# A change to a kernel

A Trainium2 kernel in Tile. Each change is traced through the code before it is run; then its result is given, and at the end why.

## The inputs

From the reference program:

~~~python
D_MODEL = 2048
BATCH = 1
SEQ = 512
DEPTH = 1
DEC_BATCH = 8
DEC_SEQ = 4
PAST_LEN = 2048
PAGE_SIZE = 128
HEAD_DIM = 64
D_CONV = D_MODEL // 2
N_HEADS = (D_MODEL // 2) // HEAD_DIM
D_ATTN = N_HEADS * HEAD_DIM
D_MIX = D_CONV + D_ATTN
CONV_A_WIDTH = 31
DIL_PATTERNS = ((128, 1), (512, 4), (2048, 16))
WIN_MAX = max(w for w, _ in DIL_PATTERNS)
ROPE_THETA = 10000.0
D_FF = 5632
FFN_CONV_WIDTH = 3
EPS = 1e-6
NEG_INF = -1e30
kernel_name = 'hymba_conformer_dilated_convffn_step'
_drawn_inputs = setup_inputs
def setup_inputs(seed: int = 0) -> dict:
    key = jax.random.key(seed)
    ks = jax.random.split(key, 26)
    def nrm(k, shape, s):
        return jax.random.normal(k, shape, jnp.float32) * s
    wb = min(WIN_MAX, PAST_LEN)
    L = DEPTH
    return {
        'x_prompt': nrm(ks[0], (BATCH, SEQ, D_MODEL), 1.0),
        'x_sample': nrm(ks[1], (DEC_BATCH, DEC_SEQ, D_MODEL), 1.0),
        'cache_win_k': nrm(ks[2], (L, DEC_BATCH, wb, N_HEADS, HEAD_DIM), 1.0),
        'cache_win_v': nrm(ks[3], (L, DEC_BATCH, wb, N_HEADS, HEAD_DIM), 1.0),
        'state_conv_a': nrm(ks[4], (L, DEC_BATCH, CONV_A_WIDTH - 1, D_CONV), 0.5),
        'state_ffn_conv': nrm(ks[5], (L, DEC_BATCH, FFN_CONV_WIDTH - 1, 2 * D_FF), 0.5),
        'c_prompt': nrm(ks[6], (BATCH, D_MODEL), 1.0),
        'c_sample': nrm(ks[7], (DEC_BATCH, D_MODEL), 1.0),
        'norm_mix_g': 1.0 + nrm(ks[8], (L, D_MODEL), 0.02),
        'norm_ffn_g': 1.0 + nrm(ks[9], (L, D_MODEL), 0.02),
        'w_ada': nrm(ks[10], (L, D_MODEL, 6 * D_MODEL), 0.5 * D_MODEL ** -0.5),
        'b_ada': nrm(ks[11], (L, 6 * D_MODEL), 0.02),
        'w_in': nrm(ks[12], (L, D_MODEL, 2 * D_CONV + 3 * D_ATTN), D_MODEL ** -0.5),
        'conv_a_w': nrm(ks[13], (L, CONV_A_WIDTH, D_CONV), CONV_A_WIDTH ** -0.5),
        'conv_a_b': nrm(ks[14], (L, D_CONV), 0.02),
        'ln_a_g': 1.0 + nrm(ks[15], (L, D_CONV), 0.02),
        'ln_a_b': nrm(ks[16], (L, D_CONV), 0.02),
        'q_norm_g': 1.0 + nrm(ks[17], (L, HEAD_DIM), 0.02),
        'k_norm_g': 1.0 + nrm(ks[18], (L, HEAD_DIM), 0.02),
        'w_out': nrm(ks[19], (L, D_MIX, D_MODEL), D_MIX ** -0.5),
        'w_up': nrm(ks[20], (L, D_MODEL, 2 * D_FF), D_MODEL ** -0.5),
        'ffn_conv_w': nrm(ks[21], (L, FFN_CONV_WIDTH, 2 * D_FF), FFN_CONV_WIDTH ** -0.5),
        'ffn_conv_b': nrm(ks[22], (L, 2 * D_FF), 0.02),
        'w_down': nrm(ks[23], (L, D_FF, D_MODEL), D_FF ** -0.5),
    }
def setup_inputs(seed=0):
    import zlib
    import numpy as np
    out = dict(_drawn_inputs(seed))
    spreads = {}
    factors = {'norm_mix_g': 2.77,
     'norm_ffn_g': 2.921,
     'conv_a_b': 8.0,
     'ln_a_g': 8.0,
     'ln_a_b': 8.0,
     'q_norm_g': 8.0,
     'k_norm_g': 2.839,
     'ffn_conv_b': 8.0}
    for name, (base, spread) in spreads.items():
        noise = np.random.default_rng([zlib.crc32(name.encode()), seed]).standard_normal(out[name].shape)
        drawn = base * np.exp(spread * noise) if base else spread * noise
        out[name] = __import__('jax').numpy.asarray(drawn.astype(out[name].dtype))
    for name, factor in factors.items():
        out[name] = (out[name] * factor).astype(out[name].dtype)
    return out
~~~

## The kernel

This version passes the check below. Parts that the changes do not touch are left out, as marked.

~~~python
from collections import deque
from contextlib import ExitStack
from functools import partial
from itertools import chain
import numpy as np
import concourse.bass as bass
import concourse.tile as tile
from concourse import mybir
F32 = mybir.dt.float32
F32R = mybir.dt.float32r
AF = mybir.ActivationFunctionType
ALU = mybir.AluOpType
AX = mybir.AxisListType
PSUM = bass.MemoryType.PSUM
P = 128
D = 2048
KT = D // P
SEQ = 512
DB = 8
DT = 4
HALF = 272
HP = 256
HS = 16
N_HEADS = 16
HD = 64
NP = N_HEADS // 2
DC = 1024
CT = DC // P
W_CONV = 31
D_FF = 5632
FT = D_FF // P
UT = 2 * FT
PAST = 2048
EPS = 1e-6
NEG = -1e30
PATTERNS = ((128, 1), (512, 4), (2048, 16))
NOLD = 896
NKEY = NOLD + DB * DT
USEG = 2 + SEQ
UW = USEG + DB * (2 + DT)
UN = UW - 2
CHUNK = 4
NCHUNK = FT // CHUNK
RAW_W = 3
RAW_S = 4
W_BUFS = 5
T_BUFS = 4
QKR = 4
XB = 1
RATE = 2.4
FRATE = 4
TAPS = 3
SIDE2 = 4
PLAN = "h1 a2 h2 a3 h3 a4 h4 a5 h5 a6 a7 h6 m s q7 n v7"
RAW_G = 12
Q = 8
YM = 2
NFIRST = 8
FIRST = ((0, 1), (1, 1), (2, 2), (4, 2), (6, 2), (8, 2), (10, 2), (12, 2), (14, 2))
ADA_STAGES = ([(k, 16 + k, n) for k, n in FIRST] + [(32, 36, 4), (40, 44, 4)] +
              [(48 + k, 64 + k, 4) for k in (0, 4, 8, 12)] + [(80, 84, 4), (88, 92, 4)])
VISITS = ([(f % CHUNK, max(0, f + 1 - CHUNK), min(f + 1, CHUNK)) for f in range(FT)] +
          [(g, FT - CHUNK + g + 1, CHUNK - 1 - g) for g in range(CHUNK - 1)])
D2D = (PAST - DT) * DC // 8
OFF_IDENT, OFF_ONES, OFF_BLK = 0, 128, 256
OFF_HMASK = 384
C_SMALL = 392
C_ROPE = 2 * 2 * HALF
C_PM = 4 * P
C_SM = NKEY
def sample_positions():
    pos = np.arange(PAST)
    keep = (pos >= PAST - 512) | (pos % 16 < DT)
    return pos[keep]
def log_mult(delta):
    m = np.zeros(delta.shape, np.int64)
    for window, dil in PATTERNS:
        m += (delta >= 0) & (delta <= window) & (delta % dil == 0)
    return np.where(m > 0, 8.0 * np.log(np.maximum(m, 1)), NEG).astype(np.float32)
def token_positions():
    s = np.tile(PAST + np.arange(DT), DB // 2)
    return np.concatenate([np.arange(256), s, np.arange(256, 512), s])
def constants():
# ... lines 84 to 93 left out
    rope = np.concatenate([np.tile(cos, (4, 1)), np.tile(np.concatenate([-sin, sin]), (2, 1))], axis=1)
# ... lines 95 to 103 left out
def build(ctx, tc, A):
    nc = tc.nc
    def pool(name, bufs=1, space=None, side=None, to=ctx):
        kw = {"name": name, "bufs": bufs}
        if space is not None:
            kw["space"] = space
        if side is not None:
            kw["side"] = side
        return to.enter_context(tc.tile_pool(**kw))
    pers = pool("pers")
    wp = pool("wp")
    hx = ctx.enter_context(ExitStack())
# ... lines 116 to 120 left out
    def f32(p, shape, name, **kw):
        return p.tile(shape, F32, name=name, **kw)
    def main_ps():
        return ps_main.tile([P, 2, 512], F32, name="acc")
    def halves(t):
        return t[:, :, 0:HALF]
    def pv(t):
        return t[:, :, 0:HP]
    def sv(t):
        return t[:, :, HP:HALF]
    def sv4(t):
        return t[:, :, HP:HALF].rearrange("p c (b t) -> p c b t", t=DT)
    def strided(view, dims):
        return bass.AP(view.tensor, view.offset, [list(view.ap[0])] + dims)
    def per_batch(ap):
        return ap.rearrange("p (c b o) -> p c b o", c=2, o=1).broadcast_to([P, 2, DB // 2, DT])
# ... lines 137 to 155 left out
    modT = f32(pers, [P, 96, 9], "modT")
    SH1, SC1, G1, SH2, SC2, G2 = (16 * i for i in range(6))
    silc = cin
    silu_ins = nc.scalar.activation(silc, cin, AF.Silu).ins
    def raw_tile():
        return rs.tile([P, 1024], F32, name="raw_s", bufs=RAW_S)
    def load_w(src):
        raw = wp.tile([P, 1024], F32, name="raw_w", bufs=RAW_W)
        ins = nc.sync.dma_start(raw, src).ins
        return raw.rearrange("p (u a m) -> p u a m", u=2, m=P), ins
    def split_w(r3):
        hi = wp.tile([P, 4, P], F32R, name="whi", bufs=3)
        lo = wp.tile([P, 4, P], F32R, name="wlo", bufs=3)
        pace[0] = split(hi, lo, r3)
        return hi, lo
    def mm3(out, whi, wlo, xhi, xlo, start, stop):
        prods = ((whi, xhi), (whi, xlo), (wlo, xhi))
        for i, (w, x) in enumerate(prods):
            for c in range(2):
                nc.tensor.matmul(out[:, c, 0:HALF], lhsT=w, rhs=x[:, c, :],
                                 start=start and i == 0, stop=stop and i == 2)
    def mm_unit(out, src, xhi, xlo, k0, start, stop):
        raw, ins = load_w(src)
        for u in range(2):
            hi, lo = split_w(raw[:, u])
            tick(TAPS)
            for a in range(4):
                k = 4 * u + a
                mm3(out, hi[:, a, :], lo[:, a, :], xhi[:, k0 + k], xlo[:, k0 + k],
                    start and k == 0, stop and k == 7)
        return ins
    def mm_pair_unit(outs, src, xhi, xlo, k0, start, stop):
        raw, _ = load_w(src)
        for u in range(2):
            hi, lo = split_w(raw[:, u])
            for a in range(4):
                k = 2 * u + a // 2
                mm3(outs[a % 2], hi[:, a, :], lo[:, a, :], xhi[:, k0 + k], xlo[:, k0 + k],
                    start and k == 0, stop and k == 3)
    def run(*gens):
        for g in gens:
            for _ in g:
                pass
# ... lines 199 to 203 left out
    def tick(n):
        credit[0] = min(credit[0] + n, len(background))
        while credit[0] >= 1:
            credit[0] -= 1
            with tc.issue_after(pace[0]):
                background.popleft()()
    def interleave(main, side, rate):
        due = 0.0
        for n, _ in enumerate(main):
            if n % 2:
                next(pend[0], None)
            due += rate
            while due >= 1.0:
                due -= 1.0
                next(side, None)
    def ada_loads(s, get):
        n = ADA_STAGES[s][2]
        for i in range(KT * n // 4):
            t = get()
            nc.sync.dma_start(t, A[f"w_ada{s}"][i])
            yield t
    def ada_stage(psp, tmp, s, loaded=None, banks=None):
        t_a, t_b, n = ADA_STAGES[s]
        groups, w = min(4, 2 * n), P * max(1, n // 2)
        per = 1024 // (groups * w)
        ps = banks[0] if banks is not None else psp.tile([P, 512], F32, name="x", bufs=XB)
        loaded = loaded or ada_loads(s, raw_tile)
        for i in range(KT // per):
            t = next(loaded)
            for k in range(per):
                kt = per * i + k
                for j in range(groups):
                    c = w * (groups * k + j)
                    nc.tensor.matmul(ps[32 * j:32 * j + 9, 0:w], lhsT=silc[:, kt, :], rhs=t[:, c:c + w],
                                     start=kt == 0, stop=kt == KT - 1)
            yield
        st = tmp.tile([P, 256], F32, name="ast", bufs=1)
        nc.gpsimd.memset(st[:, 0:w], 0.0)
        for j in range(groups):
            copy = nc.scalar.copy if j % 2 else nc.vector.tensor_copy
            copy(st[32 * j:32 * j + 9, 0:w], ps[32 * j:32 * j + 9, 0:w])
        pt = banks[1] if banks is not None else psp.tile([P, 512], F32, name="m")
        ns, nj = w // P, groups // 2
        for q in range(ns):
            nc.tensor.transpose(pt[:, q * P:(q + 1) * P], st[:, q * P:(q + 1) * P], ident)
        pt_v = pt[:, 0:w].rearrange("p (s j x) -> p j s x", s=ns, x=32)
        for u, t0 in enumerate((t_a, t_b)):
            nc.vector.tensor_tensor(
                modT[:, t0:t0 + n, :].rearrange("p (j s) r -> p j s r", j=nj),
                pt_v[:, nj * u:nj * u + nj, :, 0:9],
                b_ada[:, t0:t0 + n].rearrange("p (j s o) -> p j s o", j=nj, o=1).broadcast_to([P, nj, ns, 9]),
                op=ALU.add)
    def scale_fold(base, gains, k0, n):
        m = modT[:, base + k0:base + k0 + n, :]
        nc.vector.scalar_tensor_tensor(
            m, m, 1.0, gains[:, k0:k0 + n].rearrange("p (k o) -> p k o", o=1).broadcast_to([P, n, 9]),
            op0=ALU.add, op1=ALU.mult)
    def wtile(tmp):
        return tmp.tile([P, 2, HALF], F32, name="w", bufs=W_BUFS)
    def newton(dst, r, v, tmp, add, mul):
        a = wtile(tmp)
        nc.vector.scalar_tensor_tensor(a, v, add, r, op0=ALU.add, op1=ALU.mult)
        nc.vector.scalar_tensor_tensor(a, a, mul, r, op0=ALU.mult, op1=ALU.mult)
        nc.vector.scalar_tensor_tensor(dst, a, 1.5, r, op0=ALU.add, op1=ALU.mult)
    def rstd_from(ps, n, tmp, dst):
        r = wtile(tmp)
        nc.scalar.activation(r, halves(ps), AF.Ln, bias=eps_t[:, 0:1], scale=1.0 / n)
        nc.scalar.activation(r, r, AF.Exp, scale=-0.5)
        newton(dst, r, halves(ps), tmp, n * EPS, -0.5 / n)
    def sumsq(acc, src, tmp, first):
        if first:
            nc.scalar.activation(acc, src, AF.Square)
        else:
            sq = wtile(tmp)
            nc.scalar.activation(sq, src, AF.Square)
            nc.vector.tensor_tensor(acc, acc, sq, op=ALU.add)
    def ones_sum(ps, w, src, start=True, stop=True):
        for c in range(2):
            nc.tensor.matmul(ps[:, c, 0:HALF], lhsT=w, rhs=src[:, c, :], start=start, stop=stop)
    def modulated(xk, rstd, sc, sh, hi, lo, xn):
        nc.vector.tensor_tensor(xn, xk, rstd, op=ALU.mult)
        nc.scalar.activation(pv(xn), pv(xn), AF.Identity, bias=modT[:, sh, 0:1], scale=modT[:, sc, 0:1])
        nc.vector.tensor_tensor(sv4(xn), sv4(xn), per_batch(modT[:, sc, 1:9]), op=ALU.mult)
        nc.vector.tensor_tensor(sv4(xn), sv4(xn), per_batch(modT[:, sh, 1:9]), op=ALU.add)
        if hi is None:
            return
        nc.scalar.copy(hi, xn)
        nc.vector.tensor_tensor(lo, xn, hi.bitcast(F32), op=ALU.subtract)
    def gated_add(dst, ps, gate, tmp):
        nc.vector.scalar_tensor_tensor(pv(dst), pv(ps), modT[:, gate, 0:1], pv(dst),
                                       op0=ALU.mult, op1=ALU.add)
        t = tmp.tile([P, 2, HS], F32, name="tg", bufs=2)
        nc.vector.tensor_tensor(t.rearrange("p c (b t) -> p c b t", t=DT), sv4(ps),
                                per_batch(modT[:, gate, 1:9]), op=ALU.mult)
        nc.vector.tensor_tensor(sv(dst), sv(dst), t, op=ALU.add)
    def split(hi, lo, src):
        nc.scalar.copy(hi, src)
        return nc.vector.tensor_tensor(lo, src, hi.bitcast(F32), op=ALU.subtract).ins
    def hl_tiles():
        return (hlp.tile([P, KT, 2, HALF], F32R, name="hhi"), hlp.tile([P, KT, 2, HALF], F32R, name="hlo"))
    def half_tile():
        return halfp.tile([P, 8, 2, HALF], F32, name="half")
    mid = ctx.enter_context(ExitStack())
    psm = pool("psm", bufs=4 - XB, space=PSUM, to=mid)
    with tc.issue_after(silu_ins):
        nc.scalar.preload_act_table_set("natural_log_exp_and_others")
    b1 = mid.enter_context(ExitStack())
    rs = pool("rs", to=b1)
    wk = pool("wk", bufs=4, to=b1)
    w_in = A["w_in"]
    rope = f32(wk, [P, 2, 2, HALF], "rope", bufs=1)
# ... lines 315 to 321 left out
    def qkr_tile():
        return wk.tile([P, 2, HALF], F32, name="qkr", bufs=QKR)
# ... lines 324 to 335 left out
        ins = nc.scalar.activation(sq, xh[k // 8][:, k % 8], AF.Square).ins
# ... lines 337 to 339 left out
    with tc.issue_after(ins):
        nc.scalar.dma_start(rope, A["c_rope"])
        nc.scalar.dma_start(pm, A["c_pm"])
    def first_tile(t, blocks, k0, n):
        ps = main_ps()
        for a, (hi, lo) in enumerate(blocks):
            mm3(ps, hi, lo, xhi_k(k0 + a), xlo_k(k0 + a), a == 0, a == n - 1)
        if k0 == 0:
            nc.scalar.copy(part[:, t], halves(ps))
        else:
            nc.vector.tensor_tensor(part[:, t], halves(ps), part[:, t], op=ALU.add)
    def xhi_k(k):
        return hhi[:, k]
    def xlo_k(k):
        return hlo[:, k]
    def first_tiles(s, k0, n):
        for g in range(n):
            raw, _ = load_w(A[f"w_in0_{s}"][g])
            for u in range(2):
                hi, lo = split_w(raw[:, u])
                for j in range(4 // n):
                    first_tile((8 // n) * g + (4 // n) * u + j,
                               [(hi[:, n * j + a, :], lo[:, n * j + a, :]) for a in range(n)], k0, n)
                yield
# ... lines 364 to 374 left out
    def qk_tile(src, n, dst_new, hp):
# ... lines 376 to 383 left out
        for c in range(2):
            s_ps = psm.tile([P, 512], F32, name="m")
# ... lines 386 to 388 left out
        nc.scalar.activation(r, r, AF.Exp, scale=-0.5)
# ... lines 390 to 400 left out
    def attn_prompt(hp, qr, kr, vt):
        rows = [slice(HD * par, HD * par + HD) for par in range(2)]
        for qi in range(4):
            n = P * (qi + 1)
            shared = qi < 2
            def m_tile():
                return psm.tile([P, 512], F32, name="m")
            def t_tile():
                return wk.tile([P, 512], F32, name="t2k", bufs=T_BUFS)
# ... lines 410 to 421 left out
            for par, s_ps in enumerate(sps):
                p = both[:, 256 * par:256 * par + 256] if shared else t_tile()
                st = wk.tile([P, 3], F32, name="st", bufs=8)
# ... lines 425 to 456 left out
    def project(t):
        if t < 4:
            return part[:, t]
        ps = main_ps()
        mm_unit(ps, w_in[t, 0], hhi, hlo, 0, True, False)
        yield
        mm_unit(ps, w_in[t, 1], hhi, hlo, 8, False, True)
        src = wtile(wk)
        nc.scalar.copy(src, halves(ps))
        yield
        return src
    early = {}
    def q_part(hp):
        src = yield from project(3 * hp)
        early[hp] = qk_tile(src, 0, qs, hp)
    def qk_pair(hp):
        if hp not in early:
            yield from q_part(hp)
        qr = early.pop(hp)
        src = yield from project(3 * hp + 1)
        kr = qk_tile(src, 1, kn, hp)
        nc.scalar.dma_start(A["o_k_p"][hp], pv(kr))
        early[hp] = qr, kr
        heads_qk.add(hp)
    def v_part(hp):
# ... lines 482 to 485 left out
        vt = wk.tile([P, 4, P], F32, name="vt", bufs=1)
        t_ps = psm.tile([P, 512], F32, name="m")
# ... lines 488 to 494 left out
    def qkv(hp):
        return chain(qk_pair(hp), v_part(hp))
    def finish_attention():
        yield from pend[0]
    def ada_rest(stages, psp, tmp):
        for s in stages:
            yield from ada_stage(psp, tmp, s)
    def gate_tile(ps_g):
        sig = wtile(wk)
        sig_ins = nc.scalar.activation(sig, halves(ps_g), AF.Sigmoid).ins
        with tc.issue_after(sig_ins):
            nc.scalar.preload_act_table_set("natural_log_exp_and_others")
        return sig
    def conv_tile(i, ps_v, sig, g_p=None, g_s=None):
        if g_p is None:
            g_p = r2p.tile([P, 30 + SEQ], F32, name="g_p", bufs=2)
            g_s = r2p.tile([P, DB, 30 + DT], F32, name="g_s", bufs=2)
# ... lines 512 to 518 left out
        def win(j):
            return g_p[:, j:j + SEQ].rearrange("p (c n) -> p c n", c=2)
        def tap(j):
            nc.vector.scalar_tensor_tensor(pa, win(j), cw[:, i, j:j + 1], pa, op0=ALU.mult, op1=ALU.add)
        def sample(c):
            pr = wk.tile([P, 4, DT, W_CONV + 1], F32, name="t2k", bufs=T_BUFS)
            win_s = strided(g_s[:, 4 * c:4 * c + 4, :], [[30 + DT, 4], [1, DT], [1, W_CONV]])
            taps = cw[:, i, 0:W_CONV].rearrange("p (a o j) -> p a o j", a=1, o=1).broadcast_to([P, 4, DT, W_CONV])
            nc.vector.tensor_tensor(pr[:, :, :, 0:W_CONV], win_s, taps, op=ALU.mult)
            nc.vector.tensor_reduce(sv4(acc)[:, c], pr[:, :, :, 0:W_CONV], axis=AX.X, op=ALU.add)
            if c:
                nc.vector.tensor_scalar(sv(acc), sv(acc), cw[:, i, W_CONV:W_CONV + 1], None, op0=ALU.add)
                nc.scalar.dma_start(A["o_ca_s"][i], g_s)
        nc.scalar.activation(pa, win(0), AF.Identity, bias=cw[:, i, W_CONV:W_CONV + 1], scale=cw[:, i, 0:1])
        nc.scalar.dma_start(A["o_ca_p"][i], g_p[:, SEQ:])
        background.extend(partial(sample, c) for c in range(2))
        background.extend(partial(tap, j) for j in range(1, W_CONV))
        if i:
            background.append(lambda: nc.gpsimd.tensor_tensor(asum, acc, asum if i > 1 else mixA[:, 0], op=ALU.add))
    def conv_group(i):
        sig = None
        for t in (1, 0):
            ps = main_ps()
            for h in range(2):
                mm_unit(ps, w_in[24 + 2 * i + t, h], hhi, hlo, 8 * h, h == 0, h == 1)
                if h and t:
                    sig = gate_tile(ps)
                elif h:
                    conv_tile(i, ps, sig)
                yield
    hk = NOLD // 2
    def attn_sample(j):
        while not {2 * j, 2 * j + 1} <= heads_qk:
            yield
        qb = r2p.tile([P, DB, 2, 32], F32, name="qb")
# ... lines 554 to 561 left out
        p = r2p.tile([P, NKEY], F32, name="p")
        st = wk.tile([P, 6], F32, name="sst", bufs=2)
        for h in range(2):
            w = hk + 32 * h
            s_ps = psm.tile([P, 512], F32, name="x", bufs=XB)
# ... lines 567 to 587 left out
        nc.scalar.activation(p, p, AF.Exp, bias=st[:, 3:4], scale=0.125, accum_out=st[:, 4:5])
# ... lines 589 to 591 left out
        o_ps = psm.tile([P, 512], F32, name="x", bufs=XB)
        for kt in range(8):
            w = P if kt < 7 else 32
            if kt == 4:
                while not {2 * j, 2 * j + 1} <= heads:
                    yield
                vnew = r2p.tile([DB * DT, 1, 256], F32, name="vnew")
                t_ps = psm.tile([P, 512], F32, name="m")
# ... lines 600 to 602 left out
            if kt % 4 == 0:
                t_ps = psm.tile([P, 512], F32, name="m")
# ... lines 605 to 607 left out
                pT = wk.tile([P, 512], F32, name="t2k", bufs=T_BUFS)
# ... lines 609 to 626 left out
        om = wk.tile([P, 8, HD], F32, name="t2k", bufs=T_BUFS)
        nc.vector.tensor_tensor(om, o_ps.rearrange("p (h d) -> p h d", d=HD),
                                hmask.rearrange("p (h o) -> p h o", o=1).broadcast_to([P, 8, HD]), op=ALU.mult)
        od = wk.tile([P, HD], F32, name="t2k", bufs=T_BUFS)
        nc.vector.tensor_reduce(od, om.rearrange("p h d -> p d h"), axis=AX.X, op=ALU.add)
        t_ps = psm.tile([P, 512], F32, name="m")
        nc.tensor.transpose(t_ps[0:HD, 0:P], od, ident)
        src = t_ps[0:HD, 0:P].rearrange("p (c b n r t) -> p c b n r t", c=2, n=2, r=2, t=DT)
# ... lines 635 to 651 left out
    def stages(a, b):
        return ada_rest(range(len(FIRST) + a, len(FIRST) + b), psm, wk)
    side = chain(stages(0, 2), attn_sample(0), stages(2, 4), attn_sample(1), stages(4, 6), attn_sample(2),
                 stages(6, 7), attn_sample(3))
    ln = {}
    def ln_mean():
        tick(len(background))
        ps = main_ps()
        ones_sum(ps, ones, asum)
        ln["mean"] = wtile(wk)
        nc.scalar.activation(ln["mean"], halves(ps), AF.Copy, scale=-1.0 / DC)
        yield
    def ln_var():
        ps = main_ps()
        for i in range(CT):
            nc.vector.tensor_tensor(mixA[:, i], mixA[:, i], ln["mean"], op=ALU.add)
            sq = wtile(wk)
            nc.scalar.activation(sq, mixA[:, i], AF.Square)
            ones_sum(ps, ones, sq, start=i == 0, stop=i == CT - 1)
        ln["rstd"] = wtile(wk)
        rstd_from(ps, DC, wk, ln["rstd"])
        yield
    def ln_apply():
        for i in range(CT):
            nc.vector.tensor_tensor(mixA[:, i], mixA[:, i], ln["rstd"], op=ALU.mult)
            ins = nc.scalar.activation(mixA[:, i], mixA[:, i], AF.Silu, bias=cw[:, i, W_CONV + 2:W_CONV + 3],
                                       scale=cw[:, i, W_CONV + 1:W_CONV + 2]).ins
        with tc.issue_after(ins):
            nc.scalar.preload_act_table_set("natural_log_exp_and_others")
        yield
# ... lines 682 to 687 left out
    x2 = [half_tile()]
    nc.scalar.dma_start(x2[0], A["xT"][:, 0:8])
    def gated(m, ps, tmp):
        gated_add(x2[m // 8][:, m % 8], ps, G1 + m, tmp)
    def first_pair(h, tmp):
        pss = [main_ps(), main_ps()]
        for q in range(2):
            mm_pair_unit(pss, A["w_out0"][2 * h + q], mhi, mlo, 8 * h + 4 * q, q == 0, q == 1)
            yield
        for j in range(2):
            gated(j, pss[j], tmp)
    def conv_half():
        yield from first_pair(0, wk)
        for m in range(2, 8):
            ps = main_ps()
            mm_unit(ps, A["w_out"][m, 0], mhi, mlo, 0, True, True)
            gated(m, ps, wk)
            yield
    side = chain(finish_attention(), side)
# ... lines 707 to 723 left out
    ssum2 = op.tile([P, 2, HALF], F32, name="ssum", bufs=1)
    def finished(m):
        nc.scalar.dma_start(A["o_y"][m], x2[m // 8][:, m % 8])
    def rest():
        yield from first_pair(1, op)
        for m in range(2):
            finished(m)
            sumsq(ssum2, x2[0][:, m], op, m == 0)
        for m in range(2, KT):
            ps = main_ps()
            for h in range(1 if m < 8 else 0, 2):
                yield mm_unit(ps, A["w_out"][m, h], mhi, mlo, 8 * h, h == 0 or m < 8, h == 1)
            gated(m, ps, op)
            finished(m)
            if m < KT - 1:
                sumsq(ssum2, x2[m // 8][:, m % 8], op, False)
    last_ada = len(FIRST) + 7
    raw_g = deque()
    loads = ada_loads(last_ada, lambda: og.tile([P, 1024], F32, name="raw_g"))
    def loaded():
        while True:
            yield raw_g.popleft()
    ada = ada_stage(psf, op, last_ada, loaded(), [psf.tile([P, 512], F32, name="b") for _ in range(2)])
    for i, ins in enumerate(rest()):
        if ins is not None and i >= 6:
            if i >= 18:
                next(ada)
            with tc.issue_after(ins):
                t = next(loads, None)
            if t is not None:
                raw_g.append(t)
    for _ in range(5):
        next(ada)
    sq = wtile(op)
    nc.scalar.activation(sq, x2[1][:, 7], AF.Square)
    ps = main_ps()
    ones_sum(ps, ones, ssum2, True, False)
    ones_sum(ps, ones, sq, False, True)
    rstd2 = op.tile([P, 2, HALF], F32, name="ssum", bufs=1)
    rstd_from(ps, D, op, rstd2)
    run(ada)
    o2.close()
    hs.close()
    fs = ctx.enter_context(ExitStack())
    hf = pool("hf", to=fs)
    def operand(name, *dims):
        return [hf.tile([P, *dims, Q, HALF], F32R, name=name + n) for n in ("hi", "lo")]
    B1, B2 = operand("b1", 2), operand("b2", 2)
    T1, T2, T3 = operand("t1"), operand("t2"), operand("t3")
    B11, B21, B22, T4 = ([t[:, i] for t in b] for b, i in ((B1, 0), (B2, 0), (B2, 1), (B1, 1)))
    def normalized(h, j, n):
        x = x2[h][:, j:j + n]
        v = x.rearrange("p k c n -> p k (c n)")
        r = rstd2.rearrange("p (o c) n -> p o (c n)", o=1).broadcast_to([P, n, 2 * HALF])
        nc.vector.tensor_tensor(v, v, r, op=ALU.mult)
        k = 8 * h + j
        for c in range(2):
            xs = x[:, :, c, HP:HALF].rearrange("p k (b t) -> p k b t", t=DT)
            for base, alu in ((SC2, ALU.mult), (SH2, ALU.add)):
                m = modT[:, base + k:base + k + n, 1 + 4 * c:5 + 4 * c].rearrange("p k (b o) -> p k b o", o=1)
                nc.vector.tensor_tensor(xs, xs, m.broadcast_to([P, n, DB // 2, DT]), op=alu)
        for i in range(n):
            nc.scalar.activation(pv(x[:, i]), pv(x[:, i]), AF.Identity, bias=modT[:, SH2 + k + i, 0:1],
                                 scale=modT[:, SC2 + k + i, 0:1])
    def blocks(h, j, n):
        src = x2[h][:, j:j + n].rearrange("p k c n -> p c k n")
        hi, lo = (b[:, :, j:j + n] for b in (B1, B2)[h])
        return split(hi, lo, src)
    def combine(j, n):
        b11, b12, b21, b22 = (x2[h][:, j:j + n, c] for h in range(2) for c in range(2))
        nc.vector.tensor_tensor(b11, b12, b11, op=ALU.subtract)
        yield
        split(T1[0][:, j:j + n], T1[1][:, j:j + n], b11)
        yield
        nc.vector.tensor_tensor(b12, b22, b12, op=ALU.subtract)
        yield
        split(T3[0][:, j:j + n], T3[1][:, j:j + n], b12)
        yield
        nc.vector.tensor_tensor(b22, b22, b11, op=ALU.subtract)
        yield
        split(T2[0][:, j:j + n], T2[1][:, j:j + n], b22)
        yield
        nc.vector.tensor_tensor(b21, b21, b22, op=ALU.subtract)
        yield
    copies = [(n, b, i) for n in "kv" for b in range(DB) for i in range(8)]
    def shift_cache(ins, n=1):
        for _ in range(n):
            if copies:
                name, b, i = copies.pop(0)
                with tc.issue_after(ins):
                    nc.sync.dma_start(
                        A[f"o_{name}_s"][b, i * D2D:(i + 1) * D2D].rearrange("(p f) -> p f", p=P),
                        A[f"cache_{name}"][b, DT * DC + i * D2D:DT * DC + (i + 1) * D2D].rearrange("(p f) -> p f", p=P))
    def bank():
        return psf.tile([P, 512], F32, name="b")
    def mm1(out, whi, wlo, xhi, xlo, start, stop):
        for i, (w, x) in enumerate(((whi, xhi), (whi, xlo), (wlo, xhi))):
            nc.tensor.matmul(out[:, 0:HALF], lhsT=w, rhs=x, start=start and i == 0, stop=stop and i == 2,
                             skip_group_check=True)
    def direct(f, outs, before):
        for h in range(2):
            raws = [load_w(A["w_up"][t, h]) for t in (f, FT + f)]
            shift_cache(raws[1][1])
            for u in range(2):
                before(h, u)
                ws = [split_w(raw[:, u]) for raw, _ in raws]
                for a in range(4):
                    k = 4 * u + a
                    for out, (hi, lo) in zip(outs, ws):
                        for c in range(2):
                            mm1(out[c], hi[:, a], lo[:, a], *(b[:, c, k] for b in (B1, B2)[h]),
                                h == 0 and k == 0, h == 1 and k == 7)
    todo = deque((h, j) for h in range(2) for j in range(0, 8, 2))
    for _ in range(2):
        normalized(*todo.popleft(), 2)
    def plain(h, u):
        for j in (4 * u, 4 * u + 2):
            ins = blocks(h, j, 2)
            if todo:
                with tc.issue_after(ins):
                    normalized(*todo.popleft(), 2)
    first = [main_ps(), main_ps()]
    direct(0, [[t[:, c] for c in range(2)] for t in first], plain)
    o1.close()
    fe = pool("fe", to=fs)
    fw = f32(fe, [P, UT, 4], "fw")
    nc.scalar.dma_start(fw, A["ffn_conv"])
    nraw = [0]
    def load_u(src):
        nraw[0] += 1
        if nraw[0] % 5 in (2, 4):
            raw = fe.tile([P, 1024], F32, name="raw_x", bufs=2)
            ins = nc.sync.dma_start(raw, src).ins
            return raw.rearrange("p (u a m) -> p u a m", u=2, m=P), ins
        return load_w(src)
    us = [f32(fe, [P, UW], n, bufs=1) for n in ("usg", "usv")]
    for t in us:
        nc.gpsimd.memset(t[:, 0:2], 0.0)
    def segments(t):
        return t[:, USEG:].rearrange("p (b w) -> p b w", w=2 + DT)
    def open_us(st_in, j):
        for i, t in enumerate(us):
            nc.scalar.copy(segments(t)[:, :, 0:2], st_in[:, 2 * j + i])
    def place(us, c, op, ps, t=None):
        prompt = us[:, 2 + HP * c:2 + HP * (c + 1)]
        sample = us[:, USEG:].rearrange("p (c b w) -> p c b w", c=2, w=2 + DT)[:, c, :, 2:]
        op(prompt, ps[:, 0:HP], t and t[:, 0:HP])
        op(sample, ps[:, HP:HALF].rearrange("p (b t) -> p b t", t=DT),
           t and t[:, HP:HALF].rearrange("p (b t) -> p b t", t=DT))
    def plus(out, ps, t):
        nc.vector.tensor_tensor(out, ps, t, op=ALU.add)
    def copied(out, ps, t):
        nc.scalar.copy(out, ps)
    def state_tile(c):
        st_in = fe.tile([P, 2 * CHUNK, DB, 2], F32, name="st_in", bufs=2)
        nc.scalar.dma_start(st_in, A["state_f"][c])
        return st_in
    def placed(outs, st_in, j):
        open_us(st_in, j)
        for t, out in zip(us, outs):
            for c in range(2):
                place(t, c, copied, out[c])
    st_in = state_tile(0)
    placed([[t[:, c] for c in range(2)] for t in first], st_in, 0)
    second = [[bank(), bank()] for _ in range(2)]
    sums = chain(combine(0, 4), combine(4, 4))
    def while_sums(h, u):
        for _ in range(4):
            next(sums, None)
    direct(1, second, while_sums)
    run(sums)
    for j in (0, 4):
        split(T4[0][:, j:j + 4], T4[1][:, j:j + 4], x2[1][:, j:j + 4, 0])
    hx.close()
    fp = pool("fp", to=fs, side="right")
    def product(out, w, b, start, stop):
        for u in range(2):
            hi, lo = split_w(w[:, u])
            for a in range(4):
                k = 4 * u + a
                mm1(out, hi[:, a], lo[:, a], b[0][:, k], b[1][:, k], start and k == 0, stop and k == 7)
    def part_tile(name, bufs=1):
        return fe.tile([P, HALF], F32, name=name, bufs=bufs)
    def up_weights(f):
        g0, _ = load_u(A["w_up"][f, 0])
        v0, _ = load_u(A["w_up"][FT + f, 0])
        v1, ins = load_u(A["w_up"][FT + f, 1])
        shift_cache(ins)
        s1 = fe.tile([P, 2, 4, P], F32, name="sum", bufs=1)
        nc.vector.tensor_tensor(s1, v0, v1, op=ALU.add)
        nc.vector.tensor_tensor(v0, g0, v0, op=ALU.subtract)
        return g0, v0, v1, s1
    def up_mm(f, b1, b2, b3):
        a11, s3, a22, s1 = weights.pop(f)
        usg, usv = us
        a12, ins = load_u(A["w_up"][f, 1])
        shift_cache(ins)
        product(b1, a11, B11, True, True)
        p1 = part_tile("p1", 2)
        nc.scalar.copy(p1, b1[:, 0:HALF])
        nc.vector.tensor_tensor(a11, s1, a11, op=ALU.subtract)
        product(b2, a12, B21, True, True)
        nc.vector.tensor_tensor(a12, a12, a11, op=ALU.subtract)
        place(usg, 0, plus, b2, p1)
        product(b1, a11, T2, False, True)
        u2 = part_tile("u2")
        nc.scalar.copy(u2, b1[:, 0:HALF])
        product(b3, s1, T1, True, True)
        p5 = fp.tile([P, HALF], F32, name="p5", bufs=1)
        nc.scalar.copy(p5, b3[:, 0:HALF])
        product(b1, s3, T3, False, True)
        u3 = part_tile("u3")
        nc.scalar.copy(u3, b1[:, 0:HALF])
        place(usv, 1, plus, p5, u3)
        product(b3, a12, B22, False, True)
        place(usg, 1, plus, b3, u2)
        product(b1, a22, T4, False, True)
        place(usv, 0, copied, b1)
    def up_conv(m, us, tails, slot):
        nc.gpsimd.tensor_copy(tails[:, slot, 0, :], us[:, SEQ:SEQ + 2])
        nc.gpsimd.tensor_copy(tails[:, slot, 1:9, :], segments(us)[:, :, DT:DT + 2])
        acc = fp.tile([P, UN], F32, name="ca", bufs=2)
        nc.scalar.activation(acc, us[:, 0:UN], AF.Identity, bias=fw[:, m, 3:4], scale=fw[:, m, 0:1])
        for j in (1, 2):
            nc.vector.scalar_tensor_tensor(acc, us[:, j:j + UN], fw[:, m, j:j + 1], acc, op0=ALU.mult, op1=ALU.add)
        return acc
    acts = {}
    def gated_act(f):
        j = f % CHUNK
        gt = up_conv(f, us[0], tails[0], 2 * j)
        vl = up_conv(FT + f, us[1], tails[0], 2 * j + 1)
        nc.scalar.activation(gt, gt, AF.Silu)
        a = fp.tile([P, 2, HALF], F32, name="a", bufs=1)
        nc.vector.tensor_tensor(pv(a), gt[:, 0:SEQ].rearrange("p (c n) -> p c n", c=2),
                                vl[:, 0:SEQ].rearrange("p (c n) -> p c n", c=2), op=ALU.mult)
        def smp(t):
            return strided(t[:, USEG:UN], [[24, 2], [6, 4], [1, DT]])
        nc.vector.tensor_tensor(sv4(a), smp(gt), smp(vl), op=ALU.mult)
        hi = fp.tile([P, 2, HALF], F32R, name="ahi", bufs=5)
        lo = fp.tile([P, 2, HALF], F32R, name="alo", bufs=5)
        split(hi, lo, a)
        acts[f] = (hi, lo)
    def down(v, between=lambda: None):
        g, k0, n = VISITS[v]
        for q in range(2):
            raw, ins = load_u(A["w_down"][v, q])
            if q:
                shift_cache(ins)
            for j in range(2):
                m = 4 * g + 2 * q + j
                hi, lo = split_w(raw[:, j])
                ps = main_ps()
                for k in range(n):
                    ahi, alo = acts[k0 + k]
                    mm3(ps, hi[:, k, :], lo[:, k, :], ahi, alo, k == 0, k == n - 1)
                ym = fp.tile([P, 2, HALF], F32, name="ym", bufs=YM)
                nc.scalar.activation(pv(ym), pv(ps), AF.Copy, scale=modT[:, G2 + m, 0:1])
                nc.vector.tensor_tensor(sv4(ym), sv4(ps), per_batch(modT[:, G2 + m, 1:9]), op=ALU.mult)
                nc.gpsimd.dma_start(A["o_y"][m], ym, accum_op=ALU.add)
            if not q:
                between()
    weights = {2: up_weights(2)}
    tails = [None]
    def tails_tile():
        tails[0] = fe.tile([P, 2 * CHUNK, 9, 2], F32, name="tails", bufs=2)
    tails_tile()
    gated_act(0)
    placed(second, st_in, 1)
    gated_act(1)
    for f in range(2, FT):
        if f % CHUNK == 0:
            st_in = state_tile(f // CHUNK)
            tails_tile()
        open_us(st_in, f % CHUNK)
        if f == 2:
            t, t3 = main_ps(), main_ps()
            up_mm(f, t[:, 0], t[:, 1], t3[:, 0])
        else:
            up_mm(f, bank(), bank(), bank())
        gated_act(f)
        if f % CHUNK == CHUNK - 1:
            nc.scalar.dma_start(A["o_fc"][f // CHUNK], tails[0])
        if f == 2:
            down(0)
        def ahead():
            if f + 1 < FT:
                weights[f + 1] = up_weights(f + 1)
        down(f - 1, ahead)
    for v in range(FT - 1, len(VISITS)):
        down(v)
    assert not copies
def tok(xp, xs):
    s = xs.reshape(DB * DT, -1)
    return np.concatenate([xp[0:256], s[0:16], xp[256:512], s[16:32]], axis=0)
def untok(y):
    p = np.concatenate([y[0:256], y[272:528]], axis=0)
    s = np.concatenate([y[256:272], y[528:544]], axis=0)
    return p, s
def chan(a, n):
    return np.asarray(a).reshape(n, P).T
def kernel(**inputs):
    import concourse.bacc as _bacc
    from concourse.bass_utils import run_bass_kernel_spmd as _run
    I = {k: np.asarray(v) for k, v in inputs.items()}
    small, rope, pm, sm = constants()
    def units(w, tiles):
        a = w.reshape(2, 8, P, -1, P)
        a = a.transpose(3, 0, 2, 1, 4)
        return np.ascontiguousarray(a[tiles].reshape(len(tiles), 2, P, 8 * P))
# ... lines 1033 to 1041 left out
    qk_g = np.stack([np.tile(np.roll(g, s), 2) for s in (0, HD // 2) for g in (I["q_norm_g"][0], I["k_norm_g"][0])],
                    axis=1)
    def pair_units(w, pairs):
        a = w.reshape(4, 4, P, -1, P)[:, :, :, pairs]
        return np.ascontiguousarray(a.transpose(3, 0, 2, 1, 4, 5).reshape(len(pairs), 4, P, 8 * P))
# ... lines 1047 to 1059 left out
    w_up = units(I["w_up"][0], np.arange(UT))
# ... lines 1061 to 1085 left out
    outs = {
        "o_y": (KT, P, 2, HALF), "o_k_p": (NP, P, 2, HP), "o_v_p": (NP, P, 2, HP),
        "o_k_n": (P, NP, 2, HS), "o_v_n": (P, NP, 2, HS),
        "o_ca_p": (CT, P, 30), "o_ca_s": (CT, P, DB, 30 + DT),
        "o_fc": (NCHUNK, P, 2 * CHUNK, 9, 2),
        "o_k_s": (DB, (PAST - DT) * DC), "o_v_s": (DB, (PAST - DT) * DC),
    }
    nc = _bacc.Bacc("TRN2", target_bir_lowering=False, num_devices=1)
    aps = {k: nc.dram_tensor(k, a.shape, mybir.dt.from_np(a.dtype), kind="ExternalInput").ap()
           for k, a in arrays.items()}
    for k, s in outs.items():
        aps[k] = nc.dram_tensor(k, s, F32, kind="ExternalOutput").ap()
# ... lines 1098 to 1100 left out
    R = {k: np.asarray(r[k]) for k in outs}
    yp, ys = untok(R["o_y"].reshape(D, 2 * HALF).T)
    def heads(a):
        return np.ascontiguousarray(a.reshape(DC, SEQ).T.reshape(1, 1, SEQ, N_HEADS, HD))
    def new_rows(a):
        return a.reshape(2, HD, NP, DB, DT).transpose(3, 4, 2, 0, 1).reshape(DB, DT, N_HEADS, HD)
    def window(old, new):
        return np.concatenate([old.reshape(DB, PAST - DT, N_HEADS, HD), new_rows(new)], axis=1)[None]
# ... lines 1109 to 1119 left out
~~~

## The check

Each version is built for the chip and then run in the instruction-level simulator with its race detector on. The run must end, and the outputs must be finite and agree with the reference within bounds. A version can fail by a data race, a semaphore race, a deadlock, NaN or inf, wrong values, a read of memory that it has not written, or a refusal by the build. The simulator fills memory that was never written with NaN and refuses most reads of bytes that still belong to an earlier tile. Tile gives a tile its slot at its first write; tiles of one tag take their slots in the order in which the code first writes them, while other ready work may be reordered; a deadlock over slots is found when the kernel is built.

## Change 1, to the kernel above

~~~diff
--- before.py
+++ after.py
@@ -54,7 +54,8 @@
 PLAN = "h1 a2 h2 a3 h3 a4 h4 a5 h5 a6 a7 h6 m s q7 n v7"
 RAW_G = 12
 Q = 8
-YM = 2
+YM = 3
+PLAIN = 3
 NFIRST = 8
 FIRST = ((0, 1), (1, 1), (2, 2), (4, 2), (6, 2), (8, 2), (10, 2), (12, 2), (14, 2))
 ADA_STAGES = ([(k, 16 + k, n) for k, n in FIRST] + [(32, 36, 4), (40, 44, 4)] +
@@ -296,9 +297,12 @@
         nc.vector.tensor_tensor(t.rearrange("p c (b t) -> p c b t", t=DT), sv4(ps),
                                 per_batch(modT[:, gate, 1:9]), op=ALU.mult)
         nc.vector.tensor_tensor(sv(dst), sv(dst), t, op=ALU.add)
+    pinned = [False]
+    def pin(ins):
+        return tc.keep_in_program_order(ins) if pinned[0] else ins
     def split(hi, lo, src):
-        nc.scalar.copy(hi, src)
-        return nc.vector.tensor_tensor(lo, src, hi.bitcast(F32), op=ALU.subtract).ins
+        pin(nc.scalar.copy(hi, src))
+        return pin(nc.vector.tensor_tensor(lo, src, hi.bitcast(F32), op=ALU.subtract)).ins
     def hl_tiles():
         return (hlp.tile([P, KT, 2, HALF], F32R, name="hhi"), hlp.tile([P, KT, 2, HALF], F32R, name="hlo"))
     def half_tile():
@@ -746,18 +750,18 @@
     ada = ada_stage(psf, op, last_ada, loaded(), [psf.tile([P, 512], F32, name="b") for _ in range(2)])
     for i, ins in enumerate(rest()):
         if ins is not None and i >= 6:
-            if i >= 18:
+            if i >= 20:
                 next(ada)
             with tc.issue_after(ins):
                 t = next(loads, None)
             if t is not None:
                 raw_g.append(t)
-    for _ in range(5):
-        next(ada)
     sq = wtile(op)
     nc.scalar.activation(sq, x2[1][:, 7], AF.Square)
     ps = main_ps()
     ones_sum(ps, ones, ssum2, True, False)
+    for _ in range(2):
+        next(ada)
     ones_sum(ps, ones, sq, False, True)
     rstd2 = op.tile([P, 2, HALF], F32, name="ssum", bufs=1)
     rstd_from(ps, D, op, rstd2)
@@ -771,39 +775,42 @@
     B1, B2 = operand("b1", 2), operand("b2", 2)
     T1, T2, T3 = operand("t1"), operand("t2"), operand("t3")
     B11, B21, B22, T4 = ([t[:, i] for t in b] for b, i in ((B1, 0), (B2, 0), (B2, 1), (B1, 1)))
-    def normalized(h, j, n):
+    def normalized(h, j, n, eng):
         x = x2[h][:, j:j + n]
         v = x.rearrange("p k c n -> p k (c n)")
         r = rstd2.rearrange("p (o c) n -> p o (c n)", o=1).broadcast_to([P, n, 2 * HALF])
-        nc.vector.tensor_tensor(v, v, r, op=ALU.mult)
+        pin(nc.vector.tensor_tensor(v, v, r, op=ALU.mult))
         k = 8 * h + j
         for c in range(2):
             xs = x[:, :, c, HP:HALF].rearrange("p k (b t) -> p k b t", t=DT)
             for base, alu in ((SC2, ALU.mult), (SH2, ALU.add)):
                 m = modT[:, base + k:base + k + n, 1 + 4 * c:5 + 4 * c].rearrange("p k (b o) -> p k b o", o=1)
-                nc.vector.tensor_tensor(xs, xs, m.broadcast_to([P, n, DB // 2, DT]), op=alu)
-        for i in range(n):
-            nc.scalar.activation(pv(x[:, i]), pv(x[:, i]), AF.Identity, bias=modT[:, SH2 + k + i, 0:1],
-                                 scale=modT[:, SC2 + k + i, 0:1])
+                pin(eng.tensor_tensor(xs, xs, m.broadcast_to([P, n, DB // 2, DT]), op=alu))
+    def shifted(h, j, n):
+        for i in range(j, j + n):
+            k = 8 * h + i
+            x = x2[h][:, i]
+            pin(nc.scalar.activation(pv(x), pv(x), AF.Identity, bias=modT[:, SH2 + k, 0:1],
+                                     scale=modT[:, SC2 + k, 0:1]))
     def blocks(h, j, n):
         src = x2[h][:, j:j + n].rearrange("p k c n -> p c k n")
         hi, lo = (b[:, :, j:j + n] for b in (B1, B2)[h])
-        return split(hi, lo, src)
+        split(hi, lo, src)
     def combine(j, n):
         b11, b12, b21, b22 = (x2[h][:, j:j + n, c] for h in range(2) for c in range(2))
-        nc.vector.tensor_tensor(b11, b12, b11, op=ALU.subtract)
+        pin(nc.vector.tensor_tensor(b11, b12, b11, op=ALU.subtract))
         yield
         split(T1[0][:, j:j + n], T1[1][:, j:j + n], b11)
         yield
-        nc.vector.tensor_tensor(b12, b22, b12, op=ALU.subtract)
+        pin(nc.vector.tensor_tensor(b12, b22, b12, op=ALU.subtract))
         yield
         split(T3[0][:, j:j + n], T3[1][:, j:j + n], b12)
         yield
-        nc.vector.tensor_tensor(b22, b22, b11, op=ALU.subtract)
+        pin(nc.vector.tensor_tensor(b22, b22, b11, op=ALU.subtract))
         yield
         split(T2[0][:, j:j + n], T2[1][:, j:j + n], b22)
         yield
-        nc.vector.tensor_tensor(b21, b21, b22, op=ALU.subtract)
+        pin(nc.vector.tensor_tensor(b21, b21, b22, op=ALU.subtract))
         yield
     copies = [(n, b, i) for n in "kv" for b in range(DB) for i in range(8)]
     def shift_cache(ins, n=1):
@@ -820,30 +827,38 @@
         for i, (w, x) in enumerate(((whi, xhi), (whi, xlo), (wlo, xhi))):
             nc.tensor.matmul(out[:, 0:HALF], lhsT=w, rhs=x, start=start and i == 0, stop=stop and i == 2,
                              skip_group_check=True)
-    def direct(f, outs, before):
+    def direct(f, outs, load, step):
         for h in range(2):
-            raws = [load_w(A["w_up"][t, h]) for t in (f, FT + f)]
+            raws = [load(A["w_up"][t, h]) for t in (f, FT + f)]
             shift_cache(raws[1][1])
             for u in range(2):
-                before(h, u)
-                ws = [split_w(raw[:, u]) for raw, _ in raws]
-                for a in range(4):
-                    k = 4 * u + a
-                    for out, (hi, lo) in zip(outs, ws):
-                        for c in range(2):
-                            mm1(out[c], hi[:, a], lo[:, a], *(b[:, c, k] for b in (B1, B2)[h]),
-                                h == 0 and k == 0, h == 1 and k == 7)
-    todo = deque((h, j) for h in range(2) for j in range(0, 8, 2))
-    for _ in range(2):
-        normalized(*todo.popleft(), 2)
-    def plain(h, u):
-        for j in (4 * u, 4 * u + 2):
-            ins = blocks(h, j, 2)
-            if todo:
-                with tc.issue_after(ins):
-                    normalized(*todo.popleft(), 2)
-    first = [main_ps(), main_ps()]
-    direct(0, [[t[:, c] for c in range(2)] for t in first], plain)
+                for i, (raw, _) in enumerate(raws):
+                    hi, lo = split_w(raw[:, u])
+                    step(h, u, i)
+                    for a in range(4):
+                        k = 4 * u + a
+                        bhi, blo = (b[:, :, k] for b in (B1, B2)[h])
+                        for q, (w, x) in enumerate(((hi, bhi), (hi, blo), (lo, bhi))):
+                            for c in range(2):
+                                nc.tensor.matmul(outs[i][c][:, 0:HALF], lhsT=w[:, a], rhs=x[:, c],
+                                                 start=h == 0 and k == 0 and q == 0, stop=h == 1 and k == 7 and q == 2,
+                                                 skip_group_check=True)
+    def halves_of(ts):
+        return [[t[:, c] for c in range(2)] for t in ts]
+    todo = [(h, j, 2) for h in range(2) for j in range(0, 8, 2)]
+    pinned[0] = True
+    normalized(*todo[0], nc.vector)
+    shifted(*todo[0])
+    normalized(*todo[1], nc.gpsimd)
+    def plain(h, u, i):
+        for n in (() if i else (4 * h + 2 * u, 4 * h + 2 * u + 1)):
+            blocks(*todo[n])
+            if n < 7:
+                shifted(*todo[n + 1])
+            if n < 6:
+                normalized(*todo[n + 2], nc.gpsimd)
+    outs = [halves_of([main_ps(), main_ps()])]
+    direct(0, outs[0], load_w, plain)
     o1.close()
     fe = pool("fe", to=fs)
     fw = f32(fe, [P, UT, 4], "fw")
@@ -857,6 +872,7 @@
             return raw.rearrange("p (u a m) -> p u a m", u=2, m=P), ins
         return load_w(src)
     us = [f32(fe, [P, UW], n, bufs=1) for n in ("usg", "usv")]
+    fp = None
     for t in us:
         nc.gpsimd.memset(t[:, 0:2], 0.0)
     def segments(t):
@@ -883,19 +899,6 @@
         for t, out in zip(us, outs):
             for c in range(2):
                 place(t, c, copied, out[c])
-    st_in = state_tile(0)
-    placed([[t[:, c] for c in range(2)] for t in first], st_in, 0)
-    second = [[bank(), bank()] for _ in range(2)]
-    sums = chain(combine(0, 4), combine(4, 4))
-    def while_sums(h, u):
-        for _ in range(4):
-            next(sums, None)
-    direct(1, second, while_sums)
-    run(sums)
-    for j in (0, 4):
-        split(T4[0][:, j:j + 4], T4[1][:, j:j + 4], x2[1][:, j:j + 4, 0])
-    hx.close()
-    fp = pool("fp", to=fs, side="right")
     def product(out, w, b, start, stop):
         for u in range(2):
             hi, lo = split_w(w[:, u])
@@ -909,7 +912,7 @@
         v0, _ = load_u(A["w_up"][FT + f, 0])
         v1, ins = load_u(A["w_up"][FT + f, 1])
         shift_cache(ins)
-        s1 = fe.tile([P, 2, 4, P], F32, name="sum", bufs=1)
+        s1 = fe.tile([P, 1024], F32, name="sum", bufs=1).rearrange("p (u a m) -> p u a m", u=2, m=P)
         nc.vector.tensor_tensor(s1, v0, v1, op=ALU.add)
         nc.vector.tensor_tensor(v0, g0, v0, op=ALU.subtract)
         return g0, v0, v1, s1
@@ -919,7 +922,7 @@
         a12, ins = load_u(A["w_up"][f, 1])
         shift_cache(ins)
         product(b1, a11, B11, True, True)
-        p1 = part_tile("p1", 2)
+        p1 = part_tile("p1")
         nc.scalar.copy(p1, b1[:, 0:HALF])
         nc.vector.tensor_tensor(a11, s1, a11, op=ALU.subtract)
         product(b2, a12, B21, True, True)
@@ -963,6 +966,7 @@
         lo = fp.tile([P, 2, HALF], F32R, name="alo", bufs=5)
         split(hi, lo, a)
         acts[f] = (hi, lo)
+    spare, nym = [], [0]
     def down(v, between=lambda: None):
         g, k0, n = VISITS[v]
         for q in range(2):
@@ -976,40 +980,70 @@
                 for k in range(n):
                     ahi, alo = acts[k0 + k]
                     mm3(ps, hi[:, k, :], lo[:, k, :], ahi, alo, k == 0, k == n - 1)
-                ym = fp.tile([P, 2, HALF], F32, name="ym", bufs=YM)
+                nym[0] += 1
+                if spare and nym[0] % 2:
+                    ym = spare[nym[0] // 2 % len(spare)]
+                else:
+                    ym = fp.tile([P, 2, HALF], F32, name="ym", bufs=YM)
                 nc.scalar.activation(pv(ym), pv(ps), AF.Copy, scale=modT[:, G2 + m, 0:1])
                 nc.vector.tensor_tensor(sv4(ym), sv4(ps), per_batch(modT[:, G2 + m, 1:9]), op=ALU.mult)
                 nc.gpsimd.dma_start(A["o_y"][m], ym, accum_op=ALU.add)
             if not q:
                 between()
-    weights = {2: up_weights(2)}
-    tails = [None]
+    st_in = state_tile(0)
+    tails, weights = [None], {}
     def tails_tile():
         tails[0] = fe.tile([P, 2 * CHUNK, 9, 2], F32, name="tails", bufs=2)
     tails_tile()
-    gated_act(0)
-    placed(second, st_in, 1)
-    gated_act(1)
-    for f in range(2, FT):
+    placed(outs[0], st_in, 0)
+    sums = chain(combine(0, 4), combine(4, 4))
+    def while_sums(h, u, i):
+        next(sums, None)
+    outs.append([[bank(), bank()] for _ in range(2)])
+    direct(1, outs[1], load_u, while_sums)
+    def last_sums(h, u, i):
+        nonlocal fp
+        if h == 0:
+            next(sums, None)
+            if i:
+                next(sums, None)
+        elif u == 0:
+            j = 4 * i
+            split(T4[0][:, j:j + 4], T4[1][:, j:j + 4], x2[1][:, j:j + 4, 0])
+            if i:
+                hx.close()
+                fp = pool("fp", to=fs, side="right")
+                pinned[0] = False
+        elif i == 0:
+            gated_act(0)
+        else:
+            weights[PLAIN] = up_weights(PLAIN)
+    outs.append(halves_of([main_ps(), main_ps()]))
+    direct(2, outs[2], load_u, last_sums)
+    for f in range(1, PLAIN):
+        placed(outs[f], st_in, f)
+        gated_act(f)
+    for f in range(PLAIN, FT):
         if f % CHUNK == 0:
             st_in = state_tile(f // CHUNK)
             tails_tile()
         open_us(st_in, f % CHUNK)
-        if f == 2:
-            t, t3 = main_ps(), main_ps()
-            up_mm(f, t[:, 0], t[:, 1], t3[:, 0])
-        else:
-            up_mm(f, bank(), bank(), bank())
+        up_mm(f, bank(), bank(), bank())
         gated_act(f)
         if f % CHUNK == CHUNK - 1:
             nc.scalar.dma_start(A["o_fc"][f // CHUNK], tails[0])
-        if f == 2:
-            down(0)
+        for v in {3: (0, 1), 4: (2,)}.get(f, ()):
+            down(v)
         def ahead():
             if f + 1 < FT:
                 weights[f + 1] = up_weights(f + 1)
-        down(f - 1, ahead)
-    for v in range(FT - 1, len(VISITS)):
+        if f == PLAIN:
+            ahead()
+        else:
+            down(f - 1, ahead)
+    spare.extend(t[:, 0:2 * HALF].rearrange("p (c n) -> p c n", c=2) for t in us)
+    spare.append(fe.tile([P, 1024], F32, name="sum", bufs=1)[:, 0:2 * HALF].rearrange("p (c n) -> p c n", c=2))
+    for v in reversed(range(FT - 1, len(VISITS))):
         down(v)
     assert not copies
 def tok(xp, xs):
~~~

### Trace

1. The hunks, in order.
- `YM` 2→3 (tag `ym`, pool `fp`); `PLAIN = 3`.
- `pin` wraps instructions in `tc.keep_in_program_order`; `split` uses it.
- `next(ada)` starts at `i >= 20`; two calls sit between the two `ones_sum` calls.
- `normalized` takes an engine; the ScalarE part becomes `shifted`; `combine` is pinned.
- `direct` takes `load` and `step`; one `split_w` per raw; tags `raw_w`, `raw_x`, `whi`, `wlo`.
- `fp = None`; the old f=1 block leaves this place.
- `s1` is a [P,1024] tile of tag `sum`; `p1` has 1 buf.
- `ym` alternates with `spare` views.
- A third direct tile f=2; `up_weights(3)`, `gated_act(0)`, `hx.close()` move inside it; the `down` visits are re-timed.

2. Does `ada` run ahead of its loads? `last_ada` is the stage (80,84,4): n=4, w=256, per=1, 16 tiles. `rest()` yields i=0,1 without an instruction, i=2..7 for m=2..7, i=8..23 for m=8..15. Loads go out at i=6..21, 16 in all. Consumption is now i=20..23 (4), then 2, then 10 in `run(ada)`. At i=20 `raw_g` holds 14. The pool `og` is not printed; `RAW_G = 12` fits the old lead (i=6..17). If it has 12 slots, load 13 at i=18 needs tile 1, read by matmuls at i=20; the `w_out` loads for i=19,20 are another tag and may be reordered past it. The ada matmuls go to `banks[0]`, apart from the `ones_sum` tile. No certain fault here.

3. Are the `x2` blocks normalized and shifted before the split? Start: normalized 0, shifted 0, normalized 1. n=0: blocks 0, shifted 1, normalized 2. n=5: blocks 5, shifted 6, normalized 7. n=6: blocks 6, shifted 7. n=7: blocks 7. Each block gets all three in order. `plain` at (h,u,0) writes k=4u..4u+3 of B(h) before the matmuls of that u. GpSimd touches `xs` and `modT`, both SBUF, so the operands are legal.

4. The matmuls in `direct`. `bhi = b[:, :, k]` is [P,2,HALF]; `x[:, c]` is [P,272]; `w[:, a]` is [P,128]. `start` comes once per `outs[i][c]`, each its own 512-column bank. PSUM: `outs[0]` 4 banks, `outs[1]` 4 banks; `placed(outs[0])` precedes `outs[2]`, freeing both `main_ps` tiles. `pin` in `split` takes the returned object and `.ins` is read from its result; the builder's behaviour there is not printed.

5. Do the sums finish before T4? Two `combine` calls give 14 yields. `while_sums` runs 8 times, `last_sums` at h=0 runs 1+2+1+2 = 6. The 14th call issues the last `b21` subtraction. The T4 splits follow at (1,0,0) and (1,0,1). T4 is `B1[:, 1]`, read as c=1 only at h=0, so the overwrite at h=1 follows those reads. `hx.close()` comes after the last `x2` read.

6. Which tag does each `load_u` call take? `nraw % 5 in (2, 4)` picks `raw_x` (2 slots), otherwise `raw_w` (`RAW_W = 3`). `direct(0)` uses `load_w` and does not count.
- `direct(1)`: 1 w, 2 x, 3 w, 4 x.
- `direct(2)`: 5 w, 6 w, then at h=1 7 x, 8 w.
- `up_weights(3)` at (1,1,1): 9 x (`g0`), 10 w (`v0`), 11 w (`v1`).
Both last `split_w` calls on 7 and 8 precede that step, and they wait only on matmuls of `direct(2)`, so both release.

7. `up_mm(3)`: `a12` is 12 x. Held: x {9,12}, w {10,11}. All products consume them. `down(0)` takes 13 w, 14 x; `down(1)` 15 w, 16 w; each is released by its own splits. `ahead()` at f == PLAIN takes 17 x (`g0`), 18 w (`v0`), 19 x (`v1`). Both `raw_x` slots are now held for `up_mm(4)`.

8. `up_mm(4)`: `a12` is 20 w. Held w {18,20}, x {17,19}; all four fit. `down(2)` takes 21 w, 22 x. `down(3, ahead)`: q=0 is 23 w; `up_weights(5)` is 24 x, 25 w, 26 w; q=1 is 27 x, with 24 the only other live x tile. It fits.

9. `up_mm(5)`: `a12` is 28 w, with w {25,26,28} at 3 of 3 and x {24}. `down(4, ahead)`: q=0 is 29 x; `up_weights(6)` is 30 w, 31 w, 32 x; q=1 is 33 w, the third slot. `up_mm(6)`: `a12` is 34 x; x {32,34}, w {30,31}. `down(5)`: 35 w; weights 36 w, 37 x, 38 w; q=1 39 x. `up_mm(7)`: 40 w. `down(6)`: 41 w; weights 42 x, 43 w, 44 x; q=1 45 w. `up_mm(8)`: 46 w. `down(7)`: 47 x; weights 48 w, 49 x, 50 w; q=1 51 w; `up_mm(9)` 52 x. Six loads a trip cover all five residues; any five consecutive loads hold 3 w and 2 x. The raw tags form no cycle.

10. Does `acts` fit in 5 slots, and is every visit made? Visits: 0,1 at f=3; 2,3 at f=4; f-1 afterwards up to 42; then 46,45,44,43. All 47 occur once. `gated_act(0..4)` takes 5 slots. `gated_act(5)` needs slot of acts 0, last read by `down(3)` at f=4. `gated_act(f)` needs acts f-5, last read by visit f-2, issued at f-1. The tail reads acts 40..43, all live. Closed.

11. Does `shift_cache` empty `copies` (128)? `direct` 3×2 = 6; `up_weights` and `up_mm` for f=3..43, 41 each; `down` 47: 135 ≥ 128. Old: 4+42+42+47 = 135. The assert holds.

12. Is `us` overwritten early? `gated_act(0)` reads `us` inside `direct(2)`, before `placed(outs[1], st_in, 1)`. `tails` and `fw` exist by then; `fp` is set at (1,0,1), before (1,1,0). `s1` with 1 buf is read by `up_mm(3)` before `ahead()` writes the next. `p1` is read by `place(usg, 0, ...)` within one `up_mm`.

13. Slots around `outs[2]`: `placed(outs[2])` comes before any `down`, so `main_ps` is free; `placed(outs[1])` frees the banks before `up_mm(3)`. `up_weights(3)` VectorE ops wait for slot 8, released by an earlier split.

14. The spare views. `us` has UW = 514+48 = 562 ≥ 544 columns; the `sum` tile has 1024. In the tail `nym` runs 173..188; odd values pick `spare[86%3=2]`, then 0, 1. `pv` and `sv4` write all 544 columns before the DMA reads. Reuse of one tile waits on the DMA read through Tile's access history. Tail groups are g=2,1,0,3, so each `o_y[m]` gets one accumulate there, ordered on the same DRAM tensor as earlier visits.

15. Space. `fp` grows by one `ym`, 2176 B per partition; `fe` shrinks by one `p1`, 1088 B: net +1088 B. During `direct(2)` `fe` tags `sum` and `tails` are now allocated while `hx` is open, though `fe` was open then before too. The pools of `hx` are not printed, so the total cannot be formed.

16. Weighing. No fault is certain on the printed lines. Possible ones, by order met: a slot cycle on `raw_g` (14 loads ahead against an unprinted count), a cycle from pinned order against slot waits, a space refusal from +1088 B. The riskiest new access is the T4 split into `B1[:, 1]` inside `direct(2)`, closed by `(B1, B2)[h]` reading only B2 at h=1. The forecast is a pass, with a build-time deadlock or refusal as the residual risk.

Verdict before the run: it passes the check (chance of passing: 62 in 100).

### Result

The version passed the check. It also gave the right result on a Trainium2 chip.

## Why change 1 passed

A near version read memory that it had not written, or went out of bounds:

~~~text
RuntimeError: Attempt to read data for sbuf tensor b1hi_11751 (id: 1329) accessed memory that's potentially conflicting with
  - kn_100 (line 123, 
~~~

From that version to this one:

~~~diff
--- before.py
+++ after.py
@@ -852,10 +852,10 @@
     normalized(*todo[1], nc.gpsimd)
     def plain(h, u, i):
-        n = 4 * h + 2 * u + i
-        blocks(*todo[n])
-        if n < 7:
-            shifted(*todo[n + 1])
-        if n < 6:
-            normalized(*todo[n + 2], nc.gpsimd)
+        for n in (() if i else (4 * h + 2 * u, 4 * h + 2 * u + 1)):
+            blocks(*todo[n])
+            if n < 7:
+                shifted(*todo[n + 1])
+            if n < 6:
+                normalized(*todo[n + 2], nc.gpsimd)
     outs = [halves_of([main_ps(), main_ps()])]
     direct(0, outs[0], load_w, plain)
~~~

The weak place is `plain`, which fills `B1` and `B2` while `direct(0)` already reads them. In `direct`, `step(h, u, i)` is followed at once by `for a in range(4)` with `k = 4 * u + a`, so the first raw (i=0) reads four k blocks of `(B1, B2)[h]`. Each `blocks` call writes only two, since every entry of `todo` has n=2. The rule comes from the code: both entries for a given u must be split before the matmuls of i=0. The line `for n in (() if i else (4 * h + 2 * u, 4 * h + 2 * u + 1))` does that.

The near version used `n = 4 * h + 2 * u + i`. At (0,0,0) it split only `todo[0]`, k=0,1, and the matmuls then read k=2,3 through `bhi`; those are written only at i=1. The message is a read of `b1hi_11751` on bytes that still belonged to `kn_100`, which fits: `b1hi` is the hi half of `B1`. The instruction is not named; it is likely the matmul at k=2. On a chip that read would likely take stale data into `outs[0][0]` (not run). The kernel before the change was protected by `for j in (4 * u, 4 * u + 2)` in its `plain`.

The trace in hindsight. The forecast was right. Step 3 decided it: `plain` at (h,u,0) writes k=4u..4u+3 before the matmuls of that u.

False steps:
- Step 2 names `last_ada` as the stage (80,84,4). `last_ada = len(FIRST) + 7` is 16, and `ADA_STAGES[16]` is (88,92,4). n is 4 there too, so the counts of the step hold.
- Step 13 says the VectorE ops of `up_weights(3)` wait for slot 8. With `RAW_W = 3`, loads 8, 10 and 11 fit together; 10 and 11 need only the slots of the `raw_w` loads before 8.
- Step 15 says `sum` and `tails` are now allocated while `hx` is open. In the code their first writes come only after it closes: `hx.close()` runs at (1,0,1); `tails` is first written by `gated_act(0)` at (1,1,0), and the `sum` tile is made in `up_weights(3)` at (1,1,1). For the space the change adds nothing through these two tags, since `fe` was open with `hx` before too.

The count of 14 in step 2 (`raw_g.append` ran for i=6..19) and the tags 1..52 of steps 6 to 9 recount as listed. Steps 2, 4 and 15 rested on unprinted lines (`og`, the pools of `hx`) or on the builder's `keep_in_program_order`. The pass settles all three doubts of step 16: no `raw_g` cycle, no cycle from pinning, no space refusal. Step 16 named the T4 split as riskiest; the near version broke in `plain`.

To carry over. When a callback that produces matmul operands moves inside a new inner loop, list for the first inner trip which k blocks it has written and which the matmuls right after it read; the first reader needs all of them.
